# A change to a kernel

A Trainium2 kernel in raw Bass. Each change is traced through the code before it is run; then its result is given, and at the end why.

## The inputs

From the reference program:

~~~python
D_MODEL = 2048
BATCH = 1
SEQ = 256
DEPTH = 1
CHUNK = 64
HEAD_DIM = 64
A_Q_HEADS = D_MODEL // 2 // HEAD_DIM
A_KV_HEADS = A_Q_HEADS // 8
A_GROUP = A_Q_HEADS // A_KV_HEADS
A_WINDOW = 128
A_WINDOW_CHUNKS = A_WINDOW // CHUNK
B_HEADS = D_MODEL // 2 // HEAD_DIM
B_LEFT_CHUNKS = 8
B_REL_CLIP = 256
T5_BUCKETS = 32
T5_MAX_DIST = 128
D_FF = -(-8 * D_MODEL // (3 * 256)) * 256
A_QW = A_Q_HEADS * HEAD_DIM
A_KVW = A_KV_HEADS * HEAD_DIM
B_W = B_HEADS * HEAD_DIM
IN_COLS = A_QW + 2 * A_KVW + 3 * B_W + 2 * D_MODEL
EPS = 1e-6
NEG = -1e30
kernel_name = 'hybrid_swa_sink_chunk_relbias_block'
_drawn_inputs = setup_inputs
def setup_inputs(seed: int = 0) -> dict:
    key = jax.random.key(seed)
    ks = jax.random.split(key, 17)
    def nrm(k, shape, scale):
        return jax.random.normal(k, shape, jnp.float32) * scale
    return {
        'x': nrm(ks[0], (BATCH, SEQ, D_MODEL), 1.0),
        'norm_mix_g': 1.0 + nrm(ks[1], (DEPTH, D_MODEL), 0.02),
        'w_in': nrm(ks[2], (DEPTH, D_MODEL, IN_COLS), D_MODEL ** -0.5),
        'q_norm_a': 1.0 + nrm(ks[3], (DEPTH, HEAD_DIM), 0.02),
        'k_norm_a': 1.0 + nrm(ks[4], (DEPTH, HEAD_DIM), 0.02),
        'sink_a': nrm(ks[5], (DEPTH, A_Q_HEADS), 1.0),
        't5_bias': nrm(ks[6], (T5_BUCKETS, A_Q_HEADS), 0.3),
        'q_norm_b': 1.0 + nrm(ks[7], (DEPTH, HEAD_DIM), 0.02),
        'k_norm_b': 1.0 + nrm(ks[8], (DEPTH, HEAD_DIM), 0.02),
        'rel_bias_b': nrm(ks[9], (DEPTH, B_HEADS, 2 * B_REL_CLIP + 1), 0.3),
        'w_branch_a': nrm(ks[10], (DEPTH, A_QW, D_MODEL), A_QW ** -0.5),
        'w_branch_b': nrm(ks[11], (DEPTH, B_W, D_MODEL), B_W ** -0.5),
        'w_out': nrm(ks[12], (DEPTH, D_MODEL, D_MODEL), D_MODEL ** -0.5),
        'norm_ffn_g': 1.0 + nrm(ks[13], (DEPTH, D_MODEL), 0.02),
        'w_ffn_gate': nrm(ks[14], (DEPTH, D_MODEL, D_FF), D_MODEL ** -0.5),
        'w_ffn_up': nrm(ks[15], (DEPTH, D_MODEL, D_FF), D_MODEL ** -0.5),
        'w_ffn_down': nrm(ks[16], (DEPTH, D_FF, D_MODEL), D_FF ** -0.5),
    }
def setup_inputs(seed=0):
    import zlib
    import numpy as np
    out = dict(_drawn_inputs(seed))
    spreads = {}
    factors = {'norm_mix_g': 8.0,
     'q_norm_a': 8.0,
     'k_norm_a': 8.0,
     'sink_a': 8.0,
     'q_norm_b': 8.0,
     'k_norm_b': 8.0,
     'norm_ffn_g': 3.788}
    for name, (base, spread) in spreads.items():
        noise = np.random.default_rng([zlib.crc32(name.encode()), seed]).standard_normal(out[name].shape)
        drawn = base * np.exp(spread * noise) if base else spread * noise
        out[name] = __import__('jax').numpy.asarray(drawn.astype(out[name].dtype))
    for name, factor in factors.items():
        out[name] = (out[name] * factor).astype(out[name].dtype)
    return out
~~~

## The kernel

This version passes the check below. Parts that the changes do not touch are left out, as marked.

~~~python
from contextlib import ExitStack
import numpy as np
import concourse.bass as bass
from concourse import mybir
F32 = mybir.dt.float32
F32R = mybir.dt.float32r
ACT = mybir.ActivationFunctionType
ALU = mybir.AluOpType
AX = mybir.AxisListType
P = 128
COLS = 512
GROUP = COLS // P
HD = 64
PIECE_KT = 2
CHUNK_KT = 4
RAW_SLOTS = 4
SPLIT_SLOTS = 4
BIAS_SLOTS = 4
FF_BLOCKS = 4
DMA_RING = 2048
UNIT_KT = 4
UNIT = UNIT_KT * COLS
HI_SLOTS = 4
LO_SLOTS = 3
QUAD_SLOTS = 6
Q_STEPS = 48
B_STEPS = 24
B_QUADS = 5
EPS = 1e-6
NEG = -1e30
# ... lines 31 to 37 stand in the diff
    def __init__(self, kind, n, weight, row0, col0, cols, kts, lhs, kt0, pair):
        self.kind = kind
        self.n = n
        self.first = n == 0
        self.weight, self.row0, self.col0, self.cols = weight, row0, col0, cols
        self.kts, self.pieces = kts, kts // PIECE_KT
        self.lhs, self.kt0 = lhs, kt0
        self.pair = pair
        self.piece0 = 0
        self.chunk0 = 0
        self.set = None
        self.slot = 0
        self.done = 0
        self.prev = self.before = None
def plan(d, qa, kva, qb):
    kt = d // P
    kb = qa // P
    jobs = []
    turn = [0]
    def job(kind, n, weight, row0, col0, cols, kts, lhs, kt0, pair=None):
        if pair is None:
            pair = turn[0]
            turn[0] ^= 1
        jobs.append(Job(kind, n, weight, row0, col0, cols, kts, lhs, kt0, pair))
        return jobs[-1]
    b0 = qa + 2 * kva
    ga0 = b0 + 3 * qb
    job("qk", 0, "w_in", 0, 0, COLS, kt, "x", 0)
    job("kv", 0, "w_in", 0, qa, 2 * kva, kt, "x", 0)
    front = len(jobs)
    for n in range(2, d // COLS):
        job("ga", n, "w_in", 0, ga0 + n * COLS, COLS, kt, "x", 0, 0)
    for n in range(2):
        job("gb", n, "w_in", 0, ga0 + d + n * COLS, COLS, kt, "x", 0, 0)
    after = len(jobs)
# ... lines 73 to 95 left out
        j.before = last_of.get(j.pair)
# ... lines 97 to 258 left out
        if loads[i].name == "N3" and loads[i + 1].name == "22":
            loads[i], loads[i + 1] = loads[i + 1], loads[i]
    def last_use(load):
        p = load.panel
        return {"11": lambda: p.unit["M4"].index - 0.5, "12": lambda: p.unit["M7"].index,
                "22": lambda: p.index("M3", "M7"), "21": lambda: p.unit["M4"].index}.get(
                    load.name, lambda: p.unit[load.name].index)()
    for load in loads:
        slot = min(range(slots), key=lambda i: first_free[i] if held[i] is None else last_use(held[i]))
        load.slot = slot
        if held[slot] is not None:
            load.freed = ("sum", held[slot].panel) if held[slot].name == "11" else ("lo", last_use(held[slot]))
        held[slot] = load
        count[slot] += 1
        load.panel.slot[load.name] = slot
        load.panel.landed[load.name] = 16 * count[slot]
    freed = [("sum", load.panel) if load.name == "11" else ("lo", last_use(load)) for load in held]
    return loads, freed
def bucket_runs(buckets=32, max_dist=128):
    rel = np.arange(REL) - ORIGIN
    nb = buckets // 2
    exact = nb // 2
    n = np.abs(rel)
    large = exact + (np.log(np.maximum(n, 1) / exact) / np.log(max_dist / exact) * (nb - exact)).astype(np.int32)
    bucket = ((rel > 0) * nb + np.where(n < exact, n, np.minimum(large, nb - 1))).tolist()
    rising = [ORIGIN + 1, exact - 1, nb + 1, exact - 1]
    runs, i = [], 0
    while i < REL:
        if i == rising[0]:
            runs.append(tuple(rising))
            i += rising[1]
            continue
        count = next((c for c in range(1, REL - i) if bucket[i + c] != bucket[i]), REL - i)
        runs.append((i, count, bucket[i], 1))
# ... lines 293 to 299 stand in the diff
    NB = D // COLS
    QA, QB = w_branch_a.shape[1], w_branch_b.shape[1]
    KVA = (w_in.shape[2] - QA - 3 * QB - 2 * D) // 2
    HA = QA // HD
    KVH = KVA // HD
    PAIRS = QA // P
    NATT = 2 * PAIRS
    NH = COLS // HD
    NG = 2 * KT + 4
    HP = P // 2
    assert T == 2 and KVA == P and QA == QB and t5_heads.shape[0] == HA and S == 4 * HD
    jobs, after_branch = plan(D, QA, KVA, QB)
    PIECES = jobs[-1].piece0 + jobs[-1].pieces
    Q0 = jobs[2].piece0 - Q_STEPS
    HALVES = ((("qk", 1), ("qk", 2)), (("qk", 3), ("qk", 4)), (("qk", 5), ("v", 1)),
              (("ga", 0), ("ga", 1)))
    first_v, heads = plan_heads(KT, HALVES, Q0)
    q_units = [u for panel in heads for u in panel.order]
    q_loads, q_freed = plan_loads(q_units, [2 * RAW_SLOTS + 2 * slot + 2 for slot in range(RAW_SLOTS)] + [0, 1])
    last_q_slots = dict(zip(q_units[-10:], ((2, 2), (1, 0), (0, 1), (2, 2), (1, 0), (0, 1), (2, 2), (1, 0), (0, 1), (2, 2))))
    q_hi_free, q_lo_free = plan_splits(q_units, 0, Q0, 0, q_units[-8:], None, last_q_slots)
    B0 = after_branch.piece0 - B_STEPS
    gates, branches = plan_branch(KT, QA // P, B0, len(heads))
    b_units = [u for panel in branches for u in panel.order]
    b_loads, b_freed = plan_loads(b_units, [B0 - 2 * RAW_SLOTS + 2 * slot + 2 for slot in range(RAW_SLOTS)] + [B0 + 1])
    last_slots = dict(zip(b_units[-4:], ((3, 1), (2, 0), (0, 2), (3, 0))))
    b_hi_free, b_lo_free = plan_splits(b_units, B0, B0, B0 + 4, (), B0 + 4, last_slots)
    third_out, outs = plan_out(KT, len(heads) + len(branches), PIECES)
    last_out, panels = plan_panels(KT, w_ffn_gate.shape[2] // COLS, NB, PIECES + len(outs.order), outs.n + 1)
    units = outs.order + [u for panel in panels for u in panel.order]
    loads, _ = plan_loads(units, [PIECES - 2 * RAW_SLOTS + 2 * slot + 2 for slot in range(RAW_SLOTS)] + [0, 1])
    H_SETS = 1 + max(j.set for j in jobs if j.set is not None)
    SETS = H_SETS + NB
    last_bb = jobs[-1]
    plan_splits(units, PIECES, PIECES, None, own={outs.order[0]: (HI_SLOTS, LO_SLOTS), outs.order[1]: (HI_SLOTS + 1, LO_SLOTS + 1)},
                spare=after_branch.piece0)
    assert PIECES % SPLIT_SLOTS == 0 and jobs[2].piece0 % SPLIT_SLOTS == 0 and B0 % SPLIT_SLOTS == 0
    weights = {"w_in": w_in, "w_branch_a": w_branch_a, "w_branch_b": w_branch_b, "w_out": w_out,
               "w_ffn_gate": w_ffn_gate, "w_ffn_up": w_ffn_up, "w_ffn_down": w_ffn_down}
    ATT_PIECE0 = next(j.piece0 for j in jobs if j.kind == "ga")
    with ExitStack() as ctx:
        top = [nc.sbuf_base + (-nc.sbuf_base) % 64]
        def take(nbytes):
            offset = top[0]
            top[0] += nbytes + (-nbytes) % 32
            return offset
        def at(name, shape, dt, offset):
            return nc.alloc_sbuf_tensor_at(name, shape, dt, offset=offset)
        def sb(name, shape, dt=F32):
            return at(name, shape, dt, take(int(np.prod(shape[1:])) * 4))
        def sem(name):
            return ctx.enter_context(nc.semaphore(name))
        o_raw = take(RAW_SLOTS * CHUNK_KT * COLS * 4)
        raw = at("raw", [P, RAW_SLOTS, CHUNK_KT * COLS], F32, o_raw)
        o_oT_hi = take(KT * S * 4)
        oT_hi = at("oT_hi", [P, KT, S], F32R, o_oT_hi)
        o_w_hi = take(SPLIT_SLOTS * PIECE_KT * COLS * 4)
        w_hi = at("w_hi", [P, SPLIT_SLOTS, PIECE_KT * COLS], F32R, o_w_hi)
        o_oT_lo = take(KT * S * 4)
        oT_lo = at("oT_lo", [P, KT, S], F32R, o_oT_lo)
        o_w_lo = take(SPLIT_SLOTS * PIECE_KT * COLS * 4)
        w_lo = at("w_lo", [P, SPLIT_SLOTS, PIECE_KT * COLS], F32R, o_w_lo)
        quad = [at(f"quad{i}", [P, UNIT], F32, o_raw + i * UNIT * 4) for i in range(QUAD_SLOTS - 1)]
        quad.append(at(f"quad{QUAD_SLOTS - 1}", [P, UNIT], F32, o_oT_lo))
        u_hi = [at(f"u_hi{i}", [P, UNIT], F32R, o_w_hi + (i - 1) * UNIT * 4) for i in range(HI_SLOTS - 1)]
        u_lo = [at(f"u_lo{i}", [P, UNIT], F32R, o_w_lo + (i - 1) * UNIT * 4) for i in range(LO_SLOTS)]
        assert o_raw + (QUAD_SLOTS - 1) * UNIT * 4 <= o_w_hi - UNIT * 4 and o_oT_lo + UNIT * 4 <= o_w_lo - UNIT * 4
        o_xT_hi = take(KT * S * 4)
        o_xT_lo = take(KT * S * 4)
        xT_hi = at("xT_hi", [P, KT, S], F32R, o_xT_hi)
        xT_lo = at("xT_lo", [P, KT, S], F32R, o_xT_lo)
# ... lines 371 to 386 stand in the diff
        os_lo = at("os_lo", [P, 4, COLS], F32R, o_att + 4 * COLS * 4)
        o_sums = at("o_sums", [P, 4, COLS], F32, o_att + 4 * COLS * 4)
        o_blocks = at("o_blocks", [P, 4, COLS], F32, o_att)
        b_quad = quad[0:RAW_SLOTS] + [at(f"quad_b{RAW_SLOTS}", [P, UNIT], F32, o_att + 2 * UNIT * 4)]
        u_lo_b = at("u_lo_b", [P, UNIT], F32R, o_att + 3 * UNIT * 4)
        o_v = take(T * (QB + KVA) * 4)
        v_b = at("v_b", [P, T, QB], F32, o_v)
        v_a = at("v_a", [P, T, KVA], F32, o_v + T * QB * 4)
        t5_sb = at("t5_sb", [HA, t5_heads.shape[1]], F32, o_v)
        table_sb = at("table_sb", [HA, REL], F32, o_v + t5_heads.shape[1] * 4)
        o_bias = take(BIAS_SLOTS * 2 * 2 * P * 4)
        bias = at("bias", [P, BIAS_SLOTS, 2, 2 * P], F32, o_bias)
        bias_hi = at("bias_hi", [P, UNIT], F32R, o_bias)
        still = at("still", [P, P], F32, o_bias)
        u_hi_b = at("u_hi_b", [P, UNIT], F32R, o_v + UNIT * 4)
        h = at("h", [P, T, D], F32, o_v)
        fs_hi = at("fs_hi", [P, 4, COLS], F32R, o_v)
        fs_lo = at("fs_lo", [P, 4, COLS], F32R, o_v + 4 * COLS * 4)
        fs = at("fs", [P, 4, COLS], F32, o_v + 4 * COLS * 4)
        o_gate = take(T * D * 4)
        gate_a = [at(f"gate_a{n}", [P, T, COLS], F32, o_gate + place * T * COLS * 4) for n, place in enumerate((1, 0, 2, 3))]
        ms_lo = at("ms_lo", [P, 4, COLS], F32R, o_gate)
        ms = at("ms", [P, 4, COLS], F32, o_gate)
        xs_hi = at("xs_hi", [P, 4, COLS], F32R, o_gate)
        xs_lo = at("xs_lo", [P, 4, COLS], F32R, o_gate + 4 * COLS * 4)
        xs = at("xs", [P, 4, COLS], F32, o_gate + 4 * COLS * 4)
        part = at("part", [P, T, 2 * COLS], F32, o_gate)
        o_stage = take(4 * 2 * 3 * P * 4)
        prob = at("prob", [P, 2, 2, 3 * P], F32, o_stage)
        probT = at("probT", [P, 2, 2, 3 * P], F32, o_stage + 2 * 2 * 3 * P * 4)
        side_a = at("side_a", [P, T, COLS], F32, o_stage)
        side_b = at("side_b", [P, T, COLS], F32, o_stage + T * COLS * 4)
        staged = at("staged", [P, T, COLS], F32, o_stage + 2 * T * COLS * 4)
        evac = at("evac", [P, T, COLS], F32, o_stage)
        u_hi_stage = at("u_hi_stage", [P, UNIT], F32R, o_stage)
        b_m5 = at("b_m5", [P, GROUP, P], F32, o_stage + UNIT * 4)[:]
        u_hi.append(at(f"u_hi{HI_SLOTS - 1}", [P, UNIT], F32R, o_stage + T * COLS * 4))
        o_ms_hi = take(4 * COLS * 4)
        ms_hi = at("ms_hi", [P, 4, COLS], F32R, o_ms_hi)
# ... lines 426 to 434 stand in the diff
        x_rs = sb("x_rs", [P, T])
        h_ss = sb("h_ss", [P, T, NB])
        h_sum = sb("h_sum", [P, T])
        h_ms = sb("h_ms", [P, T])
        h_warm = sb("h_warm", [P, NB])
        h_rs = sb("h_rs", [P, T])
        q_ss = sb("q_ss", [P, T * NH])
        q_ms = sb("q_ms", [P, T * NH])
        q_rs = sb("q_rs", [P, T * NH])
        top_logit = sb("top_logit", [P, 2, 4])
        minus_top = sb("minus_top", [P, 2, 4])
        row_sum = sb("row_sum", [P, 2, 4])
        sink_gap = sb("sink_gap", [P, 2, 4])
        sink_exp = sb("sink_exp", [P, 2, 4])
        denom = sb("denom", [P, 2, 4])
        inv = sb("inv", [P, 2, 4])
        assert top[0] <= nc.sbuf_usable_end
        table = nc.dram_tensor("bias_table_a", [HA, REL], F32, kind="Internal").ap()
        bank = [ctx.enter_context(nc.psum_tensor(f"bank{i}", [P, COLS], F32)) for i in range(8)]
        S_BANK, T_BANK = 4, 6
        first_x_landed = sem("first_x_landed")
        half_w_landed = [sem(f"half_w_landed{i}") for i in range(FINE_PIECES)]
        half_hi_ready = sem("half_hi_ready")
        half_x_hi_ready = sem("half_x_hi_ready")
        half_xT_ready = sem("half_xT_ready")
        first_landed = [sem(f"first_landed{i}") for i in range(KT // PIECE_KT)]
        landed = [sem(f"landed{i}") for i in range(RAW_SLOTS)]
        early_hi_ready = sem("early_hi_ready")
        early_lo_ready = sem("early_lo_ready")
        hi_ready = sem("hi_ready")
        lo_ready = sem("lo_ready")
# ... lines 466 to 472 stand in the diff
        h_landed = sem("h_landed")
        ident_ready = sem("ident_ready")
        masks_ready = sem("masks_ready")
        gq_ready = sem("gq_ready")
        table_made = sem("table_made")
        still_ready = sem("still_ready")
        pool_step = sem("pool_step")
        dve_step = sem("dve_step")
        x_ss_ready = sem("x_ss_ready")
        x_rs_ready = sem("x_rs_ready")
        h_ss_ready = sem("h_ss_ready")
        h_sum_ready = sem("h_sum_ready")
        h_rs_ready = sem("h_rs_ready")
        x_hi_ready = sem("x_hi_ready")
        scaled_ready = sem("scaled_ready")
        scaled_hi = sem("scaled_hi")
        xT_ready = sem("xT_ready")
        heads_ready = sem("heads_ready")
        q_ss_ready = sem("q_ss_ready")
        q_rs_ready = sem("q_rs_ready")
        heads_normed = sem("heads_normed")
        turned = sem("turned")
        qk_ready = sem("qk_ready")
        v_ready = sem("v_ready")
        scores_ready = sem("scores_ready")
        scores_read = sem("scores_read")
        top_ready = sem("top_ready")
        exp_ready = sem("exp_ready")
        prob_ready = sem("prob_ready")
        prob_turned = sem("prob_turned")
        probT_ready0 = sem("probT_ready0")
        probT_ready1 = sem("probT_ready1")
        o_summed = sem("o_summed")
        o_hi = sem("o_hi")
# ... lines 507 to 619 left out
        def e_bank(panel):
            return bank[3 if panel.kind == "ba" else 3 + 2 * (bank_turn(panel) % 2)]
        x_view = x[0].rearrange("(t p) d -> p t d", p=P)
        block = ctx.enter_context(nc.Block())
        @block.sync
        def _(sp):
            out_view = out[0].rearrange("(t p) d -> p t d", p=P)
            def quad_freed(freed):
                if freed[0] == "sum":
                    sp.wait_ge(sum_ready, sums(freed[1], "Z"))
                else:
                    sp.wait_ge(lo_ready, freed[1] + 1)
            def load_chunk(j, q):
                c = j.chunk0 + q
                slot = c % RAW_SLOTS
                if c < 2 * RAW_SLOTS:
                    sp.wait_ge(lo_ready, 2 * (c - RAW_SLOTS) + 2)
                elif c < 3 * RAW_SLOTS:
                    quad_freed(q_freed[slot])
                elif c < after_branch.chunk0:
                    sp.wait_ge(lo_ready, Q_STEPS + 2 * (c - RAW_SLOTS) + 2)
                elif c < after_branch.chunk0 + RAW_SLOTS:
                    quad_freed(b_freed[slot])
                else:
                    sp.wait_ge(lo_ready, Q_STEPS + B_STEPS + 2 * (c - RAW_SLOTS) + 2)
                w = weights[j.weight]
                rows = slice(j.row0 + q * CHUNK_KT * P, j.row0 + (q + 1) * CHUNK_KT * P)
                src = w[0, rows, bass.ds(j.col0, j.cols)].rearrange("(k p) n -> p k n", p=P)
                dst = raw[:, slot, 0:CHUNK_KT * j.cols].rearrange("p (k n) -> p k n", n=j.cols)
                sp.dma_start(dst, src).then_inc(landed[slot], 16)
            def load_first(j, k):
                width = PIECE_KT * P
                cs = slice(k * width, (k + 1) * width)
                kts = slice(k * PIECE_KT, (k + 1) * PIECE_KT)
# ... lines 654 to 660 stand in the diff
                if k < FINE_PIECES:
                    if k:
                        sp.dma_start(dst[:, 0], src[:, 0]).then_inc(half_w_landed[k], 16)
                    sp.dma_start(dst[:, 1], src[:, 1]).then_inc(first_landed[k], 16)
                else:
                    sp.dma_start(dst, src).then_inc(first_landed[k], 16)
            def load_bias(i):
                b, n = i % 2, i // 2
                slot = i % BIAS_SLOTS
                if i >= BIAS_SLOTS:
                    sp.wait_ge(scores_read, i - BIAS_SLOTS + 1)
                if b:
                    src, pitch, origin = rel_bias_b, rel_bias_b.shape[2], (rel_bias_b.shape[2] - 1) // 2 - ORIGIN
                    parts = ((0, 0, 4 * HD), (HP, 0, 3 * HD))
                else:
                    src, pitch, origin = table, REL, 0
                    parts = ((0, 2 * HD, 2 * HD), (HP, HD, 2 * HD))
                for p0, key0, keys in parts:
                    rows = bass.AP(src.tensor, src.offset + 2 * n * pitch + origin + p0 + key0,
                                   [[1, HP], [pitch, 2], [1, keys]])
                    sp.dma_start(bias[p0:p0 + HP, slot, :, key0:key0 + keys], rows).then_inc(bias_landed[slot], 16)
            def load_quad(load):
                panel, name, slot, freed = load.panel, load.name, load.slot, load.freed
                if freed is None and panel.stage is q_stage:
                    if slot < RAW_SLOTS:
                        sp.wait_ge(lo_ready, 2 * RAW_SLOTS + 2 * slot + 2)
                elif freed is None and panel.stage is b_stage:
                    if slot < RAW_SLOTS:
                        sp.wait_ge(lo_ready, B0 - 2 * RAW_SLOTS + 2 * slot + 2)
                    else:
                        sp.wait_ge(piece_used, B0)
                elif freed is None:
                    if slot < RAW_SLOTS:
                        sp.wait_ge(lo_ready, PIECES - 2 * RAW_SLOTS + 2 * slot + 2)
                    else:
                        sp.wait_ge(piece_used, after_branch.piece0)
# ... lines 697 to 704 left out
                elif panel.kind == "gb":
                    w, row0, col0 = w_in, load.kt0 * P, QA + 2 * KVA + 3 * QB + D + panel.col * COLS
# ... lines 707 to 718 left out
                sp.dma_start(panel.stage.quad[slot][:].rearrange("p (k n) -> p k n", n=COLS), src).then_inc(panel.stage.landed[slot], 16)
# ... lines 720 to 725 left out
            def do_job(j):
# ... lines 727 to 738 left out
                for q in range(j.pieces // 2):
# ... lines 740 to 744 left out
                    if j is jobs[1] and q == 1:
                        for t in range(T):
                            sp.dma_start(x_rows[:, t, :], x_view[:, t, :]).then_inc(rows_landed, 16)
                    i = att_step(j, 2 * q, 4)
                    if i >= 0 and i // 2 < NATT:
                        if i == 0:
                            sp.wait_ge(table_stored, 16)
                            sp.wait_ge(masks_ready, 1)
                        load_bias(i // 2)
            run(sp, do_job)
            for c, load in enumerate(loads):
                if c > 1:
                    load_quad(load)
                if c == H_AFTER:
                    sp.wait_ge(merged, NB)
                    sp.dma_start(h[:], x_view).then_inc(h_landed, 16)
# ... lines 761 to 763 left out
            sp.wait_ge(piece_used, last_gu.index("M3", "M7") + 1)
            sp.wait_ge(out_added0, 16 * (last.down - last.col))
            sp.wait_ge(out_added1, 16 * (last.down - last.col))
            sp.dma_start(part[:], out_view[:, :, cs]).then_inc(part_landed, 16)
            sp.wait_ge(tail_ready, 2)
            sp.dma_start(out_view[:, :, cs][:, :, 0:COLS], part[:, :, 0:COLS]).then_inc(out_stored, 16)
            sp.wait_ge(tail_ready, 3)
            sp.dma_start(out_view[:, 0, cs][:, COLS:], part[:, 0, COLS:]).then_inc(out_stored, 16)
            for q in range(2):
                right = slice(COLS + q * COLS // 2, COLS + (q + 1) * COLS // 2)
                sp.wait_ge(tail_ready, 4 + q)
                sp.dma_start(out_view[:, 1, cs][:, right], part[:, 1, right]).then_inc(out_stored, 16)
            sp.wait_ge(out_added0, 16 * last.down)
            sp.wait_ge(out_added1, 16 * last.down)
            sp.wait_ge(out_stored, 64)
        @block.gpsimd
        def _(pool):
# ... lines 781 to 791 left out
            for first, count, bucket, buckets in runs:
                src = t5_sb[:, bucket:bucket + buckets]
                nc.gpsimd.tensor_copy(table_sb[:, first:first + count],
                                      src if buckets == count else src.to_broadcast([HA, count])).then_inc(table_made, 1)
# ... lines 796 to 801 left out
            rsqrt(x_rs[:], x_ms[:], x_ss[:], D, T, x_rs_ready)
# ... lines 803 to 837 left out
            for panel in panels:
                sum_q(panel)
                if panel.i == 0:
                    store_h(NB - 1)
                    pool.wait_ge(h_sum_ready, 1)
                    rsqrt(h_rs[:], h_ms[:], h_sum[:], D, T, h_rs_ready)
# ... lines 844 to 848 left out
        def _(act):
# ... lines 850 to 870 left out
            def fine_piece_hi(j, k):
# ... lines 872 to 874 left out
                act.wait_ge(first_x_landed if k == 0 else x_landed[k], 16)
                A(xT_hi[:, kt, :], x_turned[:, kt, :], ACT.Copy, scale=g_col[:, kt:kt + 1]).then_inc(half_x_hi_ready, 1)
# ... lines 877 to 880 left out
                A(xT_hi[:, kt + 1, :], x_turned[:, kt + 1, :], ACT.Copy, scale=g_col[:, kt + 1:kt + 2]).then_inc(x_hi_ready, 1)
                act.wait_ge(first_landed[k], 16)
                A(dst[:, COLS:], src[:, COLS:], ACT.Copy).then_inc(hi_ready, 1)
            def gained_to_hi(i):
                act.wait_ge(x_landed[i], 16)
                for c in range(2):
                    kt = 2 * i + c
                    ins = A(xT_hi[:, kt, :], x_turned[:, kt, :], ACT.Copy, scale=g_col[:, kt:kt + 1])
# ... lines 889 to 901 left out
            def turned_to_heads(n, kind, col):
# ... lines 903 to 905 left out
                for t in range(T):
                    if kind == "kv":
                        dst, kvs = kT_a[:, :, tokens(t)], KVH
                        scale = g_col[:, 2 * KT + 1:2 * KT + 2]
                    else:
# ... lines 911 to 915 left out
                        else:
                            scale = g_col[:, 2 * KT + 3:2 * KT + 4]
                    A(dst, bank[T_BANK + t][:, 0:kvs * P].rearrange("p (k s) -> p k s", k=kvs), ACT.Copy,
                      scale=scale).then_inc(qk_ready, 1)
            def head_out(n, t, src):
                if n:
                    act.wait_ge(heads_normed, n)
                cols = src.shape[1]
# ... lines 924 to 949 left out
                if a % 4 == 3:
                    if i + 2 == NATT:
                        split_o(i)
                    copy_probT(i + 1)
            def gate_out(j):
                gate, ready = (gate_a, ga_ready) if j.kind == "ga" else (gate_b, gb_ready)
                act.wait_ge(piece_used, j.piece0 + j.pieces)
                out_of_psum(j, lambda t: gate[j.n][:, t, :], slice(0, COLS)).then_inc(ready, 1)
            def follow(j, k, pieces):
                if j.kind in ("ga", "gb") and k == (1 if (j.kind, j.n) == ("ga", 1) else 3):
                    gate_out(j)
                if j.kind == "ba" and k < 2:
                    open_early_gb(k)
                if j.kind == "bb" and k == (5 if pieces > 4 else 3):
                    turned_to_hi(j, mT_hi, j.n)
                if j.kind == "bb" and j.n == 2 and k == 0:
                    act.wait_ge(ms_summed, 1)
                    A(ms_hi[:], ms[:], ACT.Copy).then_inc(ms_hi_ready, 1)
            def exp_scores(i):
                s = i % 2
                act.wait_ge(top_ready, i + 1)
                for e in range(2):
                    for t in range(T):
                        v = scores_of(prob[:, s], e, t)
                        q = 2 * e + t
                        A(v, v, ACT.Exp, bias=minus_top[:, s, q:q + 1],
                          accum_out=row_sum[:, s, q:q + 1]).then_inc(exp_ready, 1)
                A(sink_exp[:, s, :], sink_gap[:, s, :], ACT.Exp).then_inc(exp_ready, 1)
            def copy_probT(i):
                act.wait_ge(prob_turned, i + 1)
                A(probT[:, i % 2, 0, :], bank[T_BANK][:, 0:3 * P], ACT.Copy).then_inc(probT_ready0, 1)
            def split_o(i):
                act.wait_ge(o_summed, i + 1)
                A(oT_hi[:, (i % 2) * PAIRS + i // 2, :], out_bank(i)[:, 0:S], ACT.Copy).then_inc(o_hi, 1)
# ... lines 984 to 994 stand in the diff
                if j is after_branch:
                    do_branch()
                for k in range(j.pieces):
                    if j.prev is None and k < FINE_PIECES:
                        fine_piece_hi(j, k)
                        continue
                    if j.prev is None:
                        gained_to_hi(k)
                    split_hi(j, k)
                    if j.prev is jobs[0] and k in (3, 5):
                        t = (3, 5).index(k)
                        act.wait_ge(rows_landed, 16 * T)
                        A(x_rows[:, t, :], x_rows[:, t, :], ACT.Square,
                          accum_out=x_ss[:, t:t + 1]).then_inc(x_ss_ready, 1)
                    if j in jobs[-3:-1] and k == 3:
                        early_unit_hi(jobs[-3:-1].index(j))
                    a = att_step(j, k, SPLIT_SLOTS)
                    if a % 4 == 3 and 0 <= a < B0 - ATT_PIECE0:
                        attend(a)
                    if j.prev is not None:
                        follow(j.prev, k, j.pieces)
                    if a % 4 == 3 and 0 <= a < B0 - ATT_PIECE0:
                        exp_scores(2 * (a // 4) + 2)
                    if a % 4 != 3 and 0 <= a < B0 - ATT_PIECE0:
                        attend(a)
            def unit_hi(u):
                panel, st, slot = u.panel, u.panel.stage, u.panel.slot[u.raw]
                if u.name in ("M5", "M6", "M4"):
                    act.wait_ge(sum_ready, sums(panel, {"M5": "P", "M6": "R", "M4": "Z"}[u.name]))
                elif u.name == "M7":
                    act.wait_ge(q_summed, 16 * (panel.n + 1))
                else:
                    act.wait_ge(st.landed[slot], panel.landed[u.raw])
                if u.hi_after:
                    act.wait_ge(piece_used, u.hi_after)
                if st is f_stage and u.hi == HI_SLOTS - 1:
                    act.wait_ge(xT_ready, KT // PIECE_KT + NB)
# ... lines 1032 to 1288 left out
        def _(dve):
# ... lines 1290 to 1305 left out
            def fine_piece_lo(k):
                kt = k * PIECE_KT
                dve.wait_ge(half_x_hi_ready, k + 1)
                V.scalar_tensor_tensor(xT_lo[:, kt, :], x_turned[:, kt, :], g_col[:, kt:kt + 1], xT_hi[:, kt, :].bitcast(F32),
                                       ALU.mult, ALU.subtract).then_inc(half_xT_ready, 1)
                dve.wait_ge(x_hi_ready, k + 1)
                V.scalar_tensor_tensor(xT_lo[:, kt + 1, :], x_turned[:, kt + 1, :], g_col[:, kt + 1:kt + 2],
                                       xT_hi[:, kt + 1, :].bitcast(F32), ALU.mult, ALU.subtract).then_inc(xT_ready, 1)
            def gained_to_lo(i):
                dve.wait_ge(x_hi_ready, i + 1)
                for c in range(2):
                    kt = 2 * i + c
                    ins = V.scalar_tensor_tensor(xT_lo[:, kt, :], x_turned[:, kt, :],
                                                 g_col[:, kt:kt + 1], xT_hi[:, kt, :].bitcast(F32),
                                                 ALU.mult, ALU.subtract)
                ins.then_inc(xT_ready, 1)
            def scale_h(n, sets):
                dve.wait_ge(turned, sets)
                if n:
                    dve.wait_ge(xT_ready, KT // PIECE_KT + n)
                g0 = KT + n * GROUP
                for t in range(T):
                    ins = V.tensor_tensor(by_group(staged[:, t, :]), by_group(bank[T_BANK + t][:]),
                                          g_col[:, g0:g0 + GROUP, None].to_broadcast([P, GROUP, P]), ALU.mult)
# ... lines 1330 to 1413 left out
            def softmax_top(i):
# ... lines 1415 to 1421 left out
                for e in range(2):
                    for t in range(T):
                        q = 2 * e + t
                        tile = bias[:, i % BIAS_SLOTS, e, :] if t else bias[:, i % BIAS_SLOTS, e, P:2 * P]
                        start = NEG if b else sink[:, 2 * n + e:2 * n + e + 1]
# ... lines 1427 to 1434 left out
                else:
                    V.tensor_tensor(sink_gap[:, s, :].rearrange("p (e t) -> p e t", t=T),
                                    sink[:, 2 * n:2 * n + 2, None].to_broadcast([P, 2, T]),
# ... lines 1438 to 1443 left out
                in_order(V.reciprocal(inv[:, s, :], denom[:, s, :]))
                for e in range(2):
                    for t in range(T):
                        v = scores_of(prob[:, s], e, t)
                        V.tensor_scalar(v, v, inv[:, s, 2 * e + t:2 * e + t + 1], None, ALU.mult)\
                            .then_inc(prob_ready, 1)
            def copy_probT(i):
                dve.wait_ge(prob_turned, i + 1)
                V.tensor_copy(probT[:, i % 2, 1, :], bank[T_BANK + 1][:, 0:3 * P]).then_inc(probT_ready1, 1)
            def split_o(i):
                dve.wait_ge(o_hi, i + 1)
                at_kt = (i % 2) * PAIRS + i // 2
                V.tensor_tensor(oT_lo[:, at_kt, :], out_bank(i)[:, 0:S], oT_hi[:, at_kt, :].bitcast(F32),
                                ALU.subtract).then_inc(o_ready, 1)
            def attend(a):
                i = 2 * (a // 4)
                if a % 4 == 0:
                    if i < NATT:
                        softmax_top(i)
                        softmax_top(i + 1)
                    else:
                        split_o(i - 1)
                if a % 4 == 1:
                    if i:
                        split_o(i - 2)
                        split_o(i - 1)
                    softmax_scale(i)
                    if i == 0:
                        softmax_scale(1)
                if a % 4 == 2:
                    copy_probT(i)
                    if i:
                        softmax_scale(i + 1)
                if a % 4 == 3:
# ... lines 1478 to 1484 stand in the diff
                if j is after_branch:
                    do_branch()
                for k in range(j.pieces):
                    if j.prev is None and k < FINE_PIECES:
                        fine_piece_lo(k)
                    elif j.prev is None:
                        gained_to_lo(k)
                    split_lo(j, k)
                    if j is jobs[1]:
                        if k == 1:
                            x_block(0, 0, 0)
                        if k == 2:
                            x_block(1, 0, 1)
                        if k == 3:
                            x_block(3, 1, 1)
                        if k == 4:
                            x_block(2, 1, 0)
                            x_form(2)
                        if k == 5:
                            x_form(0)
                        if k == 6:
                            x_form(1)
                        if k == 7:
                            x_form(3)
                    if j.prev is None and k == 6:
                        for b in range(2):
                            V.tensor_scalar(gq[:, b:b + 1], g_col[:, 2 * KT + 2 * b:2 * KT + 2 * b + 1],
                                            float(HD) ** -0.5, None, ALU.mult).then_inc(gq_ready, 1)
                    if j in jobs[-3:-1] and k == 3:
                        early_unit_lo(jobs[-3:-1].index(j))
                    if j.prev is not None:
                        follow(j.prev, k, j.pieces)
                    if j is last_bb and k == 3:
                        sum_p(outs)
# ... lines 1519 to 1563 left out
            def x_block(form, group, t):
                V.tensor_tensor(by_group(blocks[:, form, :]), xT_hi[:, groups(group), tokens(t)].bitcast(F32),
                                xT_lo[:, groups(group), tokens(t)].bitcast(F32), ALU.add).then_inc(dve_step, 1)
                steps[0] += 1
            def x_form(form):
                dve.wait_ge(dve_step, steps[0])
                if form == 2:
                    ins = V.tensor_tensor(xs[:, 2, :], blocks[:, 0, :], blocks[:, 1, :], ALU.subtract)
                if form == 0:
                    ins = V.tensor_tensor(xs[:, 0, :], blocks[:, 1, :], blocks[:, 3, :], ALU.subtract)
                if form == 1:
                    ins = V.scalar_tensor_tensor(xs[:, 1, :], xs[:, 2, :], -1.0, blocks[:, 3, :], ALU.mult, ALU.subtract)
                if form == 3:
                    ins = V.tensor_tensor(xs[:, 3, :], xs[:, 1, :], blocks[:, 2, :], ALU.add)
# ... lines 1578 to 1727 left out
            def hidden_lo(panel):
                top = [bank[T_BANK + t][:] for t in range(T)]
                first = panel.block_slot == 0
                dve.wait_ge(rows_hi, T * NB + hidden_turned(panel) + (1 if first else T))
                if first:
# ... lines 1733 to 1740 left out
                for t in range(1 if first else T):
# ... lines 1742 to 1782 left out
            def first_unit(u):
# ... lines 1784 to 1806 left out
                if u.name == "M2":
                    dve.wait_ge(piece_used, last_out.unit[f"O{KT // UNIT_KT - 1}"].index + 1)
# ... lines 1809 to 1869 left out
        def _(pe):
# ... lines 1871 to 1889 left out
            def scores(i):
                b, n = i % 2, i // 2
                if i == 0:
                    pe.wait_ge(qk_ready, T * (3 * PAIRS // GROUP + 1))
# ... lines 1894 to 1898 left out
                for t in (1, 0):
                    for e in range(2):
                        rows = slice(e * HD, (e + 1) * HD)
                        keys = slice(0, (t + 1) * P)
                        k = qT[rows, 2 * PAIRS + n, keys] if b else kT_a[rows, 2 * n // (HA // KVH), keys]
                        dst = scores_bank(i, e)[:, 0:2 * P] if t else scores_bank(i, e)[:, 2 * P:3 * P]
                        ins = M(dst, qT[rows, b * PAIRS + n, tokens(t)], k, start=True, stop=True)
# ... lines 1906 to 1918 left out
            def values(i):
# ... lines 1920 to 1925 left out
                for e in range(2):
                    rows = slice(e * HD, (e + 1) * HD)
                    v, col = (v_b, (2 * n + e) * HD) if b else (v_a, 2 * n // (HA // KVH) * HD)
# ... lines 1929 to 1934 left out
            def operand_ready(j, kt):
                g = kt // GROUP
                if j.kind == "bb" and j.first and g == 0:
# ... lines 1938 to 1971 left out
            spin(SPINS)
# ... lines 1973 to 2019 left out
            def rows_of(tiles, kt0, t):
                hi, lo = tiles
# ... lines 2022 to 2139 left out
            def left_ready(panel, group):
                if panel.kind == "gu":
                    pe.wait_ge(xT_ready, KT // PIECE_KT + group + 1)
# ... lines 2143 to 2166 left out
            def out_unit(u):
                pe.wait_ge(hi_ready, u.index + 1)
                first = 4 if u.panel is last_out else 2
# ... lines 2170 to 2174 left out
                for t in range(T):
                    ins = product(u, bank[first + t], *rows_of((mT_hi, mT_lo), u.kt0, t), u.kt0 == 0)
# ... lines 2177 to 2265 left out
                    pe.wait_ge(e_seeded, panel.n + 1)
                    if u is panels[-1].order[-1]:
                        half = COLS // 2
                        product(u, bank[T_BANK], *own(panel, u.kt0, 1), True, 0, half).then_inc(e_left_summed, 1)
                        pe.wait_ge(e_left_added, 1)
                        ins = product(u, bottom(panel), *own(panel, u.kt0, 1), False, half, half)
                    else:
                        ins = product(u, bottom(panel), *own(panel, u.kt0, 1), False)
                ins.then_inc(piece_used, 1)
            for u in outs.order:
                (out_unit if u.name[0] == "U" else outs_unit)(u)
                if u.name == "M2":
                    turn_set(last_bb)
                if u.name == "N3":
                    turn_h(0)
                if u.name == "U2":
                    turn_h(1)
            for u in panels[0].order:
                if u.name[0] == "O":
                    out_unit(u)
                else:
                    unit(u)
                if u.name == "M1":
                    turn_h(NB - 2)
                if u.name == "M2":
                    turn_h(NB - 1)
            for panel in panels[1:]:
                for u in panel.order:
                    unit(u)
                    if u.name == "M2" and panel.prev.kind == "gu":
                        turn_hidden(panel.prev)
_INS = ["x", "w_in", "rel_bias_b", "w_branch_a", "w_branch_b", "w_out",
        "w_ffn_gate", "w_ffn_up", "w_ffn_down"]
# ... lines 2299 to 2309 stand in the diff
    import concourse.bacc as bacc
# ... lines 2311 to 2317 stand in the diff
        args.append(nc.dram_tensor(f"in_{name}", a.shape, mybir.dt.from_np(a.dtype), kind="ExternalInput").ap())
    out = nc.dram_tensor("out", inputs["x"].shape, F32, kind="ExternalOutput").ap()
    build(nc, *args, out)
    r = run_bass_kernel_spmd(nc, [arrays], core_ids=[0])
    return r.results[0]["out"]
~~~

## The check

Each version is built for the chip and then run in the instruction-level simulator with its race detector on. The run must end, and the outputs must be finite and agree with the reference within bounds. A version can fail by a data race, a semaphore race, a deadlock, NaN or inf, wrong values, a read of memory that it has not written, or a refusal by the build. The simulator fills memory that was never written with NaN and refuses most reads of bytes that still belong to an earlier tile.

## Change 1, to the kernel above

~~~diff
--- before.py
+++ after.py
@@ -31,7 +31,7 @@
 REL = 384
 ACT_TAILS = ((28, 29, 30), (31,), (32,))
 DVE_TAILS = ((29, 30), (31,), (32,))
-SPINS = 10
+SPINS = 8
 FINE_PIECES = 3
 ORIGIN = 255
 class Job:
@@ -293,7 +293,7 @@
         i += count
     return runs
 def build(nc, x, w_in, rel_bias_b, w_branch_a, w_branch_b, w_out, w_ffn_gate, w_ffn_up, w_ffn_down,
-          xT, gains, t5_heads, out):
+          xT, head, t5_heads, out):
     _, S, D = x.shape
     T = S // P
     KT = D // P
@@ -371,16 +371,22 @@
         x21 = at("x21", [P, KT, S], F32, o_xT_hi)[:, 0:GROUP, P:2 * P]
         m5 = at("m5", [P, KT, S], F32, o_xT_hi)[:, 0:GROUP, P:2 * P]
         f21 = at("f21", [P, KT, S], F32, o_xT_lo)[:, 0:GROUP, P:2 * P]
+        ng = NG + HA + -(NG + HA) % 8
+        o_gains = take(ng * 4)
         o_att = take(2 * KT * S * 4)
+        assert o_att == o_gains + ng * 4
+        g_col = at("g_col", [P, ng], F32, o_gains)
+        sink = g_col[:, NG:NG + HA]
         qT = at("qT", [P, 3 * PAIRS, S], F32, o_att)
         kT_a = at("kT_a", [P, KVH, S], F32, o_att + 3 * PAIRS * S * 4)
         mT_hi = at("mT_hi", [P, KT, S], F32R, o_att)
         mT_lo = at("mT_lo", [P, KT, S], F32R, o_att + KT * S * 4)
-        x_rows = at("x_rows", [P, T, D], F32, o_att)
+        x_rows = at("x_rows", [P, T, D], F32, o_att + KT * S * 4)
         fT_hi = at("fT_hi", [P, KT, S], F32R, o_att)
         fT_lo = at("fT_lo", [P, KT, S], F32R, o_att + KT * S * 4)
         blocks = at("blocks", [P, 4, COLS], F32, o_att + 2 * PAIRS * S * 4)
-        x_turned = at("x_turned", [P, KT, S], F32, o_att + KT * S * 4)
+        x_turned = at("x_turned", [P, KT, S], F32, o_att)
+        first_x = at("first_x", [P, ng + S], F32, o_gains)
         q_m5 = at("q_m5", [P, GROUP, P], F32, o_att + (3 * PAIRS + KVH) * S * 4)[:]
         assert (3 * PAIRS + KVH) * S + GROUP * P <= 2 * KT * S
         os_hi = at("os_hi", [P, 4, COLS], F32R, o_att)
@@ -426,9 +432,7 @@
         gate_b = [at(f"gate_b{n}", [P, T, COLS], F32, (o_ms_hi if n < 2 else o_v) + n % 2 * T * COLS * 4) for n in range(NB)]
         m21 = sb("m21", [P, GROUP, P])
         ident = sb("ident", [P, P])
-        g_col = sb("g_col", [P, NG + HA])
         gq = sb("gq", [P, 2])
-        sink = g_col[:, NG:NG + HA]
         minus_half = sb("minus_half", [P, T * NH])
         x_ss = sb("x_ss", [P, T])
         x_ms = sb("x_ms", [P, T])
@@ -466,7 +470,6 @@
         piece_used = sem("piece_used")
         x_landed = [sem(f"x_landed{i}") for i in range(KT // PIECE_KT)]
         rows_landed = sem("rows_landed")
-        g_landed = sem("g_landed")
         t5_landed = sem("t5_landed")
         table_stored = sem("table_stored")
         bias_landed = [sem(f"bias_landed{i}") for i in range(BIAS_SLOTS)]
@@ -654,7 +657,7 @@
                 src = weights[j.weight][0, cs, bass.ds(j.col0, j.cols)].rearrange("(k p) n -> p k n", p=P)
                 dst = raw[:, k // 2, k % 2 * PIECE_KT * COLS:(k % 2 + 1) * PIECE_KT * COLS].rearrange("p (k n) -> p k n", n=COLS)
                 if k == 0:
-                    sp.dma_start(x_turned[:, 0, :], xT[0][:, 0]).then_inc(first_x_landed, 16)
+                    sp.dma_start(first_x[:], head).then_inc(first_x_landed, 16)
                     sp.dma_start(x_turned[:, 1, :], xT[0][:, 1]).then_inc(x_landed[0], 16)
                 else:
                     sp.dma_start(x_turned[:, kts, :], xT[k]).then_inc(x_landed[k], 16)
@@ -984,11 +987,9 @@
             last_gate = jobs[jobs.index(after_branch) - 1]
             first = jobs[0]
             act.dma_start(raw[:, 0, 0:COLS], weights[first.weight][0, 0:P, bass.ds(first.col0, COLS)]).then_inc(half_w_landed[0], 16)
-            act.dma_start(g_col[:], gains).then_inc(g_landed, 16)
             act.dma_start(t5_sb[:], t5_heads).then_inc(t5_landed, 16)
             act.wait_ge(ident_ready, 1)
             A(sink_gap[:, 0, :], ident[:, 0:4], ACT.Copy)
-            act.wait_ge(g_landed, 16)
             def do_job(j):
                 if j is jobs[2]:
                     do_heads()
@@ -1478,7 +1479,7 @@
                     if i + 2 == NATT:
                         split_o(i)
                     copy_probT(i + 1)
-            dve.wait_ge(g_landed, 16)
+            dve.wait_ge(first_x_landed, 16)
             def do_job(j):
                 if j is jobs[2]:
                     do_heads()
@@ -2299,11 +2300,13 @@
 def by_k_tile(x):
     s, d = x.shape
     return np.ascontiguousarray(x.T.reshape(d // (PIECE_KT * P), PIECE_KT, P, s).transpose(0, 2, 1, 3))
-def gain_columns(inputs):
+def gains_and_first(inputs, first):
     tiles = [inputs[name][0].reshape(-1, P).T for name in ("norm_mix_g", "norm_ffn_g")]
     pairs = [np.tile(inputs[name][0], 2)[:, None] for name in ("q_norm_a", "k_norm_a", "q_norm_b", "k_norm_b")]
     sink = [np.broadcast_to(inputs["sink_a"][0], (P, inputs["sink_a"].shape[-1]))]
-    return np.ascontiguousarray(np.concatenate(tiles + pairs + sink, axis=1))
+    gains = np.concatenate(tiles + pairs + sink, axis=1)
+    gains = np.pad(gains, ((0, 0), (0, -gains.shape[1] % 8)))
+    return np.ascontiguousarray(np.concatenate([gains, first.reshape(P, -1)], axis=1))
 def t5_by_head(inputs):
     return np.ascontiguousarray(inputs["t5_bias"].T)
 def kernel(**inputs):
@@ -2311,7 +2314,8 @@
     from concourse.bass_utils import run_bass_kernel_spmd
     nc = bacc.Bacc("TRN2", target_bir_lowering=False, num_devices=1, dynamic_dma_scratch_size=DMA_RING)
     arrays, args = {}, []
-    laid_out = {"xT": by_k_tile(inputs["x"][0]), "gains": gain_columns(inputs), "t5_heads": t5_by_head(inputs)}
+    xT = by_k_tile(inputs["x"][0])
+    laid_out = {"xT": xT, "head": gains_and_first(inputs, xT[0][:, 0]), "t5_heads": t5_by_head(inputs)}
     for name in _INS + list(laid_out):
         a = laid_out[name] if name in laid_out else np.ascontiguousarray(inputs[name])
         arrays[f"in_{name}"] = a
~~~

### Trace

1. The hunks, in order:
 - `SPINS` goes from 10 to 8, a count handed to `spin(SPINS)` on TensorE.
 - `build` takes `head` in place of `gains`.
 - The SBUF layout gets `ng`, `o_gains`, an assert, and `g_col` and `sink` placed there. `x_rows` moves to `o_att + KT * S * 4`, `x_turned` moves to `o_att`, and `first_x` spans gains plus k-tile 0.
 - The old `g_col` and `sink` go.
 - The semaphore `g_landed` goes.
 - SP's first x DMA writes `first_x` from `head`.
 - ACT loses the gains DMA and its `g_landed` wait.
 - DVE's opening wait becomes `first_x_landed`.
 - The host builds `head`, padded to a multiple of 8 columns, and passes it.

2. Shape of `head`. KT = 2048/128 = 16, so NG = 2·16+4 = 36; HA = 16; the sum is 52. `-(NG + HA) % 8` is -52 mod 8 = 4, so ng = 56, or 224 bytes. The host joins 16+16+4+16 = 52 columns, pads by 4 to 56, and appends `xT[0][:, 0]`, which is [128, 256] because `by_k_tile` yields (8, 128, 2, 256). Result [128, 312], and `first_x` is [P, 56+256] = [128, 312]. They agree.

3. Does the tail of `first_x` land on `x_turned[:, 0, :]`? `take(224)` advances exactly 224, a multiple of 32, so `o_att == o_gains + 224` and the assert holds. Bytes 224 to 1248 of `first_x` are o_att+0 to o_att+1024, which is k-tile 0 of `x_turned` at its new base. The SBUF total grows by 224 − 208 = 16 bytes in place of the old `g_col`; a small growth.

4. Argument order: `laid_out` holds xT, head, t5_heads, and the signature reads `xT, head, t5_heads, out`. It matches.

5. Do readers of `g_col` still wait? ACT's first printed gain read is in `fine_piece_hi` with k = 0: `act.wait_ge(first_x_landed if k == 0 else x_landed[k], 16)` stands directly before the `A(xT_hi[:, kt, :], ... scale=g_col[...])`. The only other removed line on ACT is the wait itself; the `sink_gap` copy above it reads `ident`. Later ACT reads come after this wait on a strict FIFO engine. DVE waits `first_x_landed` 16 before `do_job`, so its gain, `gq` and `sink` reads are behind the full DMA. A single 16 increment on that semaphore means all of the data is in, as the Trainium skill's page "DMA: Bandwidth & Descriptors" states for the full count. Closed.

6. Byte map from `o_att`, with S = 256, PAIRS = 1024/128 = 8, D = 2048:
 - `x_turned`: 16·256·4 = 16384 bytes, 0 to 16384.
 - `x_rows`: base 16384, T·D·4 = 16384 bytes, so 16384 to 32768; row t = 0 is 16384 to 24576, t = 1 is 24576 to 32768.
 - `blocks`: base `2 * PAIRS * S * 4` = 16384, size 4·512·4 = 8192, so 16384 to 24576.
 - `qT`: 0 to 24576; `kT_a`: 24576 to 26624.
 In the earlier layout `x_rows` held 0 to 16384 and `blocks` lay over `x_turned` k-tiles 0 to 7, which are consumed by job 0. Now `blocks` covers exactly `x_rows[:, 0, :]`.

7. Is `x_rows` loaded on top of live `x_turned`? The two halves are disjoint, as before. No fault there.

8. Are `blocks` and `x_rows` live together? SP, in jobs[1] at q = 1, issues `sp.dma_start(x_rows[:, t, :], x_view[:, t, :]).then_inc(rows_landed, 16)` for t = 0, 1. `jobs[1].chunk0` should be 4 (job 0 has 8 pieces, 4 chunks), so chunk 5 waits `lo_ready` ≥ 2·1+2 = 4 if it is loaded before; lines 740 to 744 are left out, but that threshold belongs to job 0. ACT, in the job whose `prev` is jobs[0], at k = 3 waits `rows_landed` 32 and runs `A(x_rows[:, 0, :], x_rows[:, 0, :], ACT.Square, accum_out=x_ss[:, 0:1])`, in place; at k = 5 it does t = 1.
 DVE, in jobs[1]: `x_block(0, 0, 0)` at k = 1, `x_block(1, 0, 1)` at k = 2, `x_block(3, 1, 1)` at k = 3, `x_block(2, 1, 0)` and `x_form(2)` at k = 4, then forms 0, 1, 3 at k = 5, 6, 7. Each `x_block` writes 2048 bytes of `x_rows[:, 0, :]`: form 0 at 16384, form 1 at 18432, form 2 at 20480, form 3 at 22528.

9. Does any line order them? `x_block` contains no wait; the wait printed in `x_form` is on `dve_step`, DVE's own counter. DVE's opening wait is on `first_x_landed`. The neighbour `split_lo(j, k)` is left out; for k up to 3 the most it can take from ACT's split at the same k is a point before the Square, because ACT issues `split_hi(j, k)` ahead of the k = 3 Square. So at k = 1 and 2 ACT has not reached its `rows_landed` wait in program order, and nothing printed makes DVE's writes follow the DMA, or makes the DMA wait for jobs[1] blocks. At k = 3 `x_block(3, 1, 1)` and ACT's Square on the same bytes run side by side. At k = 5, `x_form(0)` reads `blocks[:, 1]` and `blocks[:, 3]`, bytes the Square wrote.

10. Could SP's issue rather be held until the blocks were consumed? That would need ACT's Square at k = 3 to come after DVE's `x_form(3)` at k = 7; ACT waits `rows_landed` at k = 3 inside its own stream, before its later splits, so DVE would in turn be short of those splits. No order makes both uses valid: either the DMA overwrites the blocks or the blocks overwrite x rows before they are squared. Values would be wrong as well, `x_ss` and the `xs` forms both, but finite.

11. Remaining places. `qT` overlaps both `x_turned` and `x_rows`, and `kT_a` overlaps `x_rows`; printed lines put `do_heads` at jobs[2], and the writers' waits are partly left out, so nothing is concluded. `SPINS` only changes a count. No wait or increment on `g_landed` remains in the printed lines.

12. Ranking: one certain fault, the overlap of `x_rows[:, 0, :]` with `blocks`. Its first appearance is DVE's unordered write of `blocks[:, 0]` against the SP DMA's write of `x_rows[:, 0]`, then against ACT's in-place Square. The race detector should report this as a data race before the output comparison can show wrong values.

Verdict before the run: it fails with a data race (chance of passing: 4 in 100).

### Result

The version read memory that it had not written, or went out of bounds.

~~~text
RuntimeError: Attempt to read data for sbuf tensor x_turned_80 (id: 37) accessed memory that's potentially conflicting with
  - first_x_81 (line 347, 
~~~

## Trying a fix

The message refuses a read through `x_turned_80` (id 37) of bytes that `first_x_81` holds; line 347 is the shared allocation in `at`, and the text is cut there. `head` lands through `first_x`: bytes 224 to 1248 are `x_turned[:, 0, :]`, which `fine_piece_hi` reads at k = 0. The address is right, but the reading tensor differs from the written one. `g_col`, and `sink` through it, repeat the slip in bytes 0 to 224. All of them must be views of one tensor; separate aliases at any offset keep the fault. Steps 8 to 12 found another fault: `blocks` now covers `x_rows[:, 0, :]`. It belongs over dead x tiles; bytes 8192 to 16384 also become q heads 8 to 15, likely written only after products of the x forms.

~~~diff
--- before.py
+++ after.py
@@ -376,5 +376,6 @@
         o_att = take(2 * KT * S * 4)
         assert o_att == o_gains + ng * 4
-        g_col = at("g_col", [P, ng], F32, o_gains)
+        gains_x = at("gains_x", [P, ng + KT * S], F32, o_gains)
+        g_col = gains_x[:, 0:ng]
         sink = g_col[:, NG:NG + HA]
         qT = at("qT", [P, 3 * PAIRS, S], F32, o_att)
@@ -385,7 +386,7 @@
         fT_hi = at("fT_hi", [P, KT, S], F32R, o_att)
         fT_lo = at("fT_lo", [P, KT, S], F32R, o_att + KT * S * 4)
-        blocks = at("blocks", [P, 4, COLS], F32, o_att + 2 * PAIRS * S * 4)
-        x_turned = at("x_turned", [P, KT, S], F32, o_att)
-        first_x = at("first_x", [P, ng + S], F32, o_gains)
+        blocks = at("blocks", [P, 4, COLS], F32, o_att + PAIRS * S * 4)
+        x_turned = gains_x[:, ng:ng + KT * S].rearrange("p (k s) -> p k s", s=S)
+        first_x = gains_x[:, 0:ng + S]
         q_m5 = at("q_m5", [P, GROUP, P], F32, o_att + (3 * PAIRS + KVH) * S * 4)[:]
         assert (3 * PAIRS + KVH) * S + GROUP * P <= 2 * KT * S
~~~

The DMA and the readers of gains, sinks and x tiles now name one tensor, so the refusal should go; addresses and the space total stay. `blocks` leaves `x_rows` and lies over x tiles 8 to 15, whose ACT reads DVE has awaited through `x_hi_ready` in job 0. The risk is in left-out lines: a use of `g_col` or `x_turned` that a view does not support, or a head write over `blocks` or `q_m5` over `x_rows` that is not ordered. Chance of passing: 83 in 100.

The patched version passed the check.

The pass confirms that views of `gains_x` end the refusal. Those lines only quiet the check: their addresses, the waits and the merged DMA are unchanged. Moving `blocks` cures the overlap, but no run tested it alone, or on a chip, and its choice of offset guessed at left-out lines. "All of them must be views" is too wide for `x_turned` alone: beside `g_col` and `sink`, only its k-tile 0 needed it. "q heads 8 to 15" are `qT` tiles, two heads each.

## Why change 1 failed

The deciding rule is the check's own: most reads under one tensor of bytes last written under another are refused, whatever the address and the wait. Before the change each buffer had its own DMA under its own name. On a chip the read would be sound, since the offsets agree and the full 16 means landed; only the checker objects to it.

The overlap of `blocks` and `x_rows` has another rule: two buffers need disjoint bytes or an enforced order between their uses. It could put wrong bytes on a chip too (not run).

The trace in hindsight. Step 3 asked "Does the tail of `first_x` land on `x_turned[:, 0, :]`?", matched the addresses, and went no further. Step 5 checked only the waits for `g_col`. The separate `at(...)` calls, set against the check's stated refusal of bytes belonging to an earlier tile, would have pointed to ACT's first gained copy, in job 0.

Steps 6 to 9 found a second fault that is genuine by the printed lines, but it arises only in `jobs[1]`, so step 12 was wrong to rank it first. Step 9's "at k = 1 and 2 ACT has not reached its `rows_landed` wait" does not follow: ACT runs its own stream and may already be past that wait when DVE is at k = 1. Step 10's "No order makes both uses valid" is too strong: the printed lines allow ACT's Square of `x_rows[:, 0, :]` to finish before DVE's first `x_block`, but none of them enforces it. The patched version keeps the two apart: `blocks` covers 8192 to 16384, the consumed k-tiles 8 to 15. The original kernel did so as well, with `x_rows` at 0 to 16384 and `blocks` above it.

Step 3's growth of 16 bytes is wrong: `take` rounded the old 208 bytes up to 224, so these buffers grow by nothing.

To carry over. When one DMA is merged to fill two buffers, check the tensor handle under which each later reader names the bytes, not only the address and the wait; views of one allocation pass where a read through a second, overlapping tensor is refused.
